# A change to a kernel

A Trainium2 kernel in raw Bass for eight cores. Each change is traced through the code before it is run; then its result is given, and at the end why.

## The inputs

From the reference program:

~~~python
D_MODEL = 2048
BATCH = 8
SEQ = 2048
DEPTH = 1
HEAD_DIM = 128
N_HEADS_SB = 8
N_HEADS_FOX = 8
D_SB = N_HEADS_SB * HEAD_DIM
D_FOX = N_HEADS_FOX * HEAD_DIM
D_FF = -(-8 * D_MODEL // (3 * 256)) * 256
Q_BLOCK = 128
RMS_EPS = 1e-6
SPLIT_SIZES = (D_SB, D_SB, D_SB, D_FOX, D_FOX, D_FOX, N_HEADS_FOX, D_MODEL, D_MODEL)
SPLIT_POINTS = (D_SB, 2 * D_SB, 3 * D_SB,
                3 * D_SB + D_FOX, 3 * D_SB + 2 * D_FOX, 3 * D_SB + 3 * D_FOX,
                3 * D_SB + 3 * D_FOX + N_HEADS_FOX,
                3 * D_SB + 3 * D_FOX + N_HEADS_FOX + D_MODEL)
D_IN = 3 * D_SB + 3 * D_FOX + N_HEADS_FOX + 2 * D_MODEL
kernel_name = "hybrid_stickbreak_forgetting_gated_block"
def setup_inputs(seed: int = 0) -> dict:
    key = jax.random.key(seed)
    ks = jax.random.split(key, 14)
    f32 = jnp.float32
    def dense(k, fan_in, fan_out):
        return jax.random.normal(k, (DEPTH, fan_in, fan_out), f32) * (fan_in ** -0.5)
    def gain(k):
        return 1.0 + 0.02 * jax.random.normal(k, (DEPTH, D_MODEL), f32)
    return {
        "x": jax.random.normal(ks[0], (BATCH, SEQ, D_MODEL), f32),
        "norm_mix_pre": gain(ks[1]),
        "norm_mix_post": gain(ks[2]),
        "w_in": dense(ks[3], D_MODEL, D_IN),
        "b_forget": 3.0 + 0.1 * jax.random.normal(ks[4], (DEPTH, N_HEADS_FOX), f32),
        "w_branch_sb": dense(ks[5], D_SB, D_MODEL),
        "w_branch_fox": dense(ks[6], D_FOX, D_MODEL),
        "w_out": dense(ks[7], D_MODEL, D_MODEL),
        "norm_ffn_pre": gain(ks[8]),
        "norm_ffn_post": gain(ks[9]),
        "w_ffn_gate": dense(ks[10], D_MODEL, D_FF),
        "w_ffn_up": dense(ks[11], D_MODEL, D_FF),
        "w_ffn_down": dense(ks[12], D_FF, D_MODEL),
    }
~~~

## The kernel

This version passes the check below. Parts that the changes do not touch are left out, as marked.

~~~python
import numpy as np
import ml_dtypes
from contextlib import ExitStack
import concourse.bass as bass
import concourse.mybir as mybir
from concourse.bass_utils import run_bass_kernel_spmd
F32 = mybir.dt.float32
BF16 = mybir.dt.bfloat16
AF = mybir.ActivationFunctionType
ALU = mybir.AluOpType
D = 2048
S = 2048
NH = 8
DH = 128
DFF = 5632
DIN = 10248
KC = D // 128
FC = DFF // 128
NB = S // 128
NCH = S // 512
EPS = 1e-6
SCALE = DH ** -0.5
COL_F = 6144
COL_GSB = 6152
COL_GFX = 8200
EPOCH = 30000
class Res:
    __slots__ = ("name", "w", "rs")
    def __init__(self, name):
        self.name = name
        self.w = None
        self.rs = {}
class DSem:
    __slots__ = ("sem", "count")
    def __init__(self, sem):
        self.sem = sem
        self.count = 0
class Eng:
    def __init__(self, kb, name):
        self.kb = kb
        self.name = name
        self.sem = kb.new_sem("e_" + name)
        self.own_sems = {self.sem}
        self.count = 0
        self.waited = {}
        self.prog = []
    def wait(self, ev):
        sem, val = ev
        if self.waited.get(sem, 0) >= val:
            return
        self.prog.append(("w", sem, val))
        self.waited[sem] = val
    def tick(self):
        if self.count >= EPOCH:
            self.sem = self.kb.new_sem("e_" + self.name)
            self.own_sems.add(self.sem)
            self.count = 0
        self.count += 1
        return (self.sem, self.count)
    def replay(self, eng):
        for it in self.prog:
            if it[0] == "w":
                eng.wait_ge(it[1], it[2])
            else:
                _, calls, sem, inc = it
# ... lines 66 to 72 left out
class KB:
    def __init__(self, nc, stack):
        self.nc = nc
        self.stack = stack
        self.nsem = 0
        self.pe = Eng(self, "pe")
        self.act = Eng(self, "act")
        self.dve = Eng(self, "dve")
        self.pool = Eng(self, "pool")
        self.sp = Eng(self, "sp")
    def new_sem(self, name):
        self.nsem += 1
        return self.stack.enter_context(self.nc.semaphore(f"{name}_{self.nsem}"))
    def dsem(self, name):
        return DSem(self.new_sem("d_" + name))
    @staticmethod
    def _deps(reads, writes):
        evs = []
        for r in reads:
            if r.w is not None:
                evs.append(r.w)
        for r in writes:
            if r.w is not None:
                evs.append(r.w)
            for s, v in r.rs.items():
                evs.append((s, v))
        return evs
    @staticmethod
    def _commit(ev, reads, writes):
        s, v = ev
        for r in reads:
            if r.rs.get(s, 0) < v:
                r.rs[s] = v
        for r in writes:
            r.w = ev
            r.rs = {}
    def op(self, E, meth, kw, reads=(), writes=()):
        return self.group(E, [(meth, kw)], reads, writes)
    def group(self, E, calls, reads=(), writes=()):
        for ev in self._deps(reads, writes):
            if E is self.pe and ev[0] in E.own_sems:
                continue
            E.wait(ev)
        ev = E.tick()
        E.prog.append(("o", list(calls), ev[0], 1))
        self._commit(ev, reads, writes)
        return ev
    def dma(self, Q, ds, out, in_, reads=(), writes=()):
        return self.dma_multi(Q, ds, [(out, in_)], reads, writes)
    def dma_multi(self, Q, ds, pairs, reads=(), writes=()):
        for ev in self._deps(reads, writes):
            Q.wait(ev)
        Q.prog.append(("o", [("dma_start", dict(out=o, in_=i)) for o, i in pairs], ds.sem, 16))
        ds.count += 16 * len(pairs)
        ev = (ds.sem, ds.count)
        self._commit(ev, reads, writes)
        return ev
class Alloc:
    BASE = 16512
    LIMIT = 16512 + 212736
    def __init__(self, nc):
        self.nc = nc
        self.top = self.BASE
        self.n = 0
        self.live = []
        self.dead = []
    def mark(self):
        return self.top
    def release(self, m):
        keep = []
        for it in self.live:
            (self.dead if it[0] >= m else keep).append(it)
        self.live = keep
        self.top = m
    def kill(self, res):
        keep = []
        for it in self.live:
            (self.dead if it[2] is res else keep).append(it)
        self.live = keep
    def register(self, off, end, res):
        for (o, e, r) in self.dead:
            if o < end and off < e:
                evs = list(r.rs.items())
                if r.w is not None:
                    evs.append(r.w)
                for s_, v in evs:
                    if res.rs.get(s_, 0) < v:
                        res.rs[s_] = v
        self.live.append((off, end, res))
    def alloc(self, name, shape, dtype):
        nbytes = int(np.prod(shape[1:])) * (2 if dtype == BF16 else 4)
        off = (self.top + 63) // 64 * 64
        assert off + nbytes <= self.LIMIT, f"SBUF overflow allocating {name}: {off + nbytes - self.LIMIT} over"
        self.top = off + nbytes
        self.last_off = off
        self.last_end = off + nbytes
        self.n += 1
        return self.nc.alloc_sbuf_tensor_at(f"{name}_{self.n}", shape, dtype, offset=off)
class Filler:
    def __init__(self, items, nticks):
        self.items = list(items)
        self.left = max(1, nticks)
        self.credit = 0.0
    def tick(self, w=1):
        if self.items:
            self.credit += len(self.items) * min(1.0, w / max(1, self.left))
        self.left -= w
        while self.credit >= 1.0 - 1e-9 and self.items:
            self.items.pop(0)()
            self.credit -= 1.0
    def burst(self, k):
        for _ in range(k):
            if self.items:
                self.items.pop(0)()
    def flush(self):
        while self.items:
            self.items.pop(0)()
class Slot:
    def __init__(self, kb, name, shape, dtype, dma=False):
        self.t = kb.al.alloc(name, shape, dtype)
        self.r = Res(name)
        kb.al.register(kb.al.last_off, kb.al.last_end, self.r)
        self.ds = kb.dsem(name) if dma else None
        self.kb = kb
        self.name = name
        self.off = kb.al.last_off
    def view(self, shape, dtype):
        kb = self.kb
        kb.al.n += 1
        return kb.nc.alloc_sbuf_tensor_at(f"{self.name}_v{kb.al.n}", shape, dtype, offset=self.off)
class WStream:
    def __init__(self, kb, stage, q):
        self.kb = kb
        self.stage = list(stage)
        self.q = q
        self.ahead = 1
        self.far = 1
        self.hold = False
        self.ce = kb.dve
        self.items = []
# ... lines 213 to 215 left out
        self.nu = 0
    def add(self, src, dst, own=False):
        self.items.append((src, dst, own))
    def queue(self, q):
        self.q = q
        for sl in self.stage:
            sl.ds = self.kb.dsem(sl.name)
    def load(self):
        sl = self.stage[self.turn % len(self.stage)]
        self.turn += 1
        src = self.items[len(self.at)][0]
        self.kb.dma(self.q, sl.ds, sl.t[:, :, :].rearrange("p a b -> p (a b)"),
                    src.rearrange("p a b -> p (a b)"), writes=[sl.r])
        self.at.append(sl)
    def pump(self):
        kb = self.kb
        while self.nc < len(self.items):
            src, dst, own = self.items[self.nc]
            if self.nc >= self.nu + (self.far if own else self.ahead):
                break
            if len(self.at) == self.nc:
                self.load()
            sl = self.at[self.nc]
            kb.op(self.ce, "tensor_copy", dict(out=dst.t[:, :, :].rearrange("p a b -> p (a b)"),
                                              in_=sl.t[:, :, :].rearrange("p a b -> p (a b)")),
                  reads=[sl.r], writes=[dst.r])
            self.nc += 1
        while not self.hold and len(self.at) < min(len(self.items), self.nc + len(self.stage)):
            self.load()
    def use(self):
        dst = self.items[self.nu][1]
        self.nu += 1
        self.pump()
        return dst
def build_nc(debug=None, upto=99):
    nc = bass.Bass("TRN2", target_bir_lowering=False)
    G = {}
    G["wqkv_t"] = nc.dram_tensor("wqkv_t", [48, 128, KC, 128], F32, kind="ExternalInput").ap()
    G["wf_t"] = nc.dram_tensor("wf_t", [128, KC, 8], F32, kind="ExternalInput").ap()
    G["wg_t"] = nc.dram_tensor("wg_t", [32, 128, KC, 128], F32, kind="ExternalInput").ap()
    G["wb_t"] = nc.dram_tensor("wb_t", [KC, 128, 2 * NH, 128], F32, kind="ExternalInput").ap()
    G["wo_t"] = nc.dram_tensor("wo_t", [16, 128, 4, 512], F32, kind="ExternalInput").ap()
    G["wfg_t"] = nc.dram_tensor("wfg_t", [FC, 128, KC, 128], F32, kind="ExternalInput").ap()
    G["wfu_t"] = nc.dram_tensor("wfu_t", [FC, 128, KC, 128], F32, kind="ExternalInput").ap()
    G["wfd_t"] = nc.dram_tensor("wfd_t", [44, 128, 4, 512], F32, kind="ExternalInput").ap()
    G["bf_d"] = nc.dram_tensor("bfg", [128, 128], F32, kind="ExternalInput").ap()
    G["cbf_d"] = nc.dram_tensor("cbf", [128, 3 * 128], BF16, kind="ExternalInput").ap()
    G["cf_d"] = nc.dram_tensor("cf32", [128, 4 * 128 + 1], F32, kind="ExternalInput").ap()
    G["x"] = nc.dram_tensor("x", [S, D], F32, kind="ExternalInput").ap()
    G["grow"] = nc.dram_tensor("grow", [4, 128, D], F32, kind="ExternalInput").ap()
    G["out"] = nc.dram_tensor("out", [S, D], F32, kind="ExternalOutput").ap()
    G["OTs"] = nc.dram_tensor("OTs", [2 * NH, DH, S], BF16).ap()
    G["Ls"] = nc.dram_tensor("Ls", [NH, NB, 128], F32).ap()
    G["mixs"] = nc.dram_tensor("mixs", [S, D], F32).ap()
    G["hs"] = nc.dram_tensor("hs", [S, D], F32).ap()
    G["u2s"] = nc.dram_tensor("u2s", [S, D], BF16).ap()
    G["ffs"] = nc.dram_tensor("ffs", [S, D], F32).ap()
    G["dbg"] = None
    if debug is not None:
        G["dbg"] = {k: nc.dram_tensor("dbg_" + k, shp, dt, kind="ExternalOutput").ap()
                    for k, (shp, dt) in debug.items()}
    with ExitStack() as top:
        arena = top.enter_context(nc.sbuf_tensor("arena", [128, 212736], mybir.dt.uint8))
        kb = KB(nc, top)
        kb.al = Alloc(nc)
        banks = []
        pairs = []
        for i in range(4):
            t = top.enter_context(nc.psum_tensor(f"ps{i}", [128, 1024], F32))
# ... lines 285 to 290 left out
            def _(e):
                kb.sp.replay(e)
            @block.tensor
            def _(e):
                kb.pe.replay(e)
            @block.scalar
            def _(e):
                kb.act.replay(e)
            @block.vector
            def _(e):
                kb.dve.replay(e)
            @block.gpsimd
            def _(e):
                kb.pool.replay(e)
    return nc
def _emit(nc, kb, banks, pairs, G, upto):
    PE, ACT, DVE, POOL, SP = kb.pe, kb.act, kb.dve, kb.pool, kb.sp
    al = kb.al
    wqkv_t, wf_t, wg_t, wb_t, wo_t = G["wqkv_t"], G["wf_t"], G["wg_t"], G["wb_t"], G["wo_t"]
# ... lines 310 to 317 left out
    kb.dma(SP, cbf.ds, cbf.t[:, :], cbf_d, writes=[cbf.r])
    def small_loads():
        kb.dma(SP, bfg.ds, bfg.t[:, :], bf_d, writes=[bfg.r])
        kb.dma(SP, wf32.ds, wf32.t[:, :, :], wf_t, writes=[wf32.r])
# ... lines 322 to 338 left out
    wbf = [Slot(kb, f"wbf{i}", [128, KC, 128], BF16) for i in range(4)]
# ... lines 340 to 344 left out
    uTr = [Res(f"uT_{i}") for i in range(NB)]
    uTr[0], uTr[8] = uTh[0].r, uTh[1].r
# ... lines 347 to 349 left out
    uTg = [Res(f"uTg_{i}") for i in range(NB)]
    for i in range(NB):
        kb.al.live.append((uTh[i // 8].off, uTh[i // 8].off + KC * S, uTg[i]))
    m_att = al.mark()
    def uTs(k, a, b):
        hf = a // 1024
        return uTh[hf].t[:, k, a - hf * 1024:b - hf * 1024]
    def dump(name, src_ap, src_res, dst_ap=None):
        if dbg is None or name not in dbg:
            return
        ds = kb.dsem("dbg" + name)
        ev = kb.dma(SP, ds, dbg[name] if dst_ap is None else dst_ap, src_ap, reads=[src_res])
        final_events.append(ev)
    def finish():
        for ev in final_events:
            SP.wait(ev)
    def mk_qkv(par):
        q_ = Slot(kb, f"qT{par}", [128, S], BF16)
        k_ = Slot(kb, f"kT{par}", [128, S], BF16)
        v_ = Slot(kb, f"V{par}", [128, NB, 128], BF16)
        return (q_, k_, v_)
    m_q = al.mark()
    al.top = al.LIMIT - 6 * S
    qkv = [mk_qkv(0)]
    al.top = m_q
    al.LIMIT -= 6 * S
    NXS = 5
# ... lines 377 to 386 left out
    def xload(i):
        kb.dma(SP, xs[i % NXS].ds, xs[i % NXS].t[:, :], xn[i * 128:(i + 1) * 128, :], writes=[xs[i % NXS].r])
    def front_block(i):
        x, u = xs[i % NXS], ut[i % 2]
        kb.op(ACT, "activation", dict(out=sqj.t[:, :], in_=x.t[:, :], func=AF.Square, accum_out=rs1.t[:, i:i + 1]),
              reads=[x.r], writes=[sqj.r, rs1r[i]])
        kb.op(ACT, "activation", dict(out=rs1.t[:, 16 + i:17 + i], in_=rs1.t[:, i:i + 1], func=AF.Ln, scale=1.0 / D,
                                      bias=eps_f), reads=[cf.r], writes=[rs1r[i]])
        kb.op(ACT, "activation", dict(out=rs1.t[:, 32 + i:33 + i], in_=rs1.t[:, 16 + i:17 + i], func=AF.Exp, scale=-0.5),
              writes=[rs1r[i]])
        kb.op(DVE, "scalar_tensor_tensor", dict(out=u.t[:, :], in0=x.t[:, :], scalar=rs1.t[:, 32 + i:33 + i],
                                                in1=g1.t[:, :], op0=ALU.mult, op1=ALU.mult),
              reads=[x.r, rs1r[i], g1.r], writes=[u.r])
        if i + NXS < NB:
            xload(i + NXS)
    def front_turn(i):
        u = ut[i % 2]
        hf, c0 = i // 8, (i % 8) * 128
        for g in range(2):
            bt, br_ = banks[(2, 3, 6, 7)[2 * (i % 2) + g]]
            btb = bt[:, :].bitcast(BF16)
            kb.group(PE, [("transpose", dict(out=btb[:, k * 128:(k + 1) * 128],
                                             in_=u.t[:, (8 * g + k) * 128:(8 * g + k + 1) * 128],
                                             identity=ident_bf)) for k in range(8)],
                     reads=[u.r, cbf.r], writes=[br_])
            src = btb[:, 0:1024].rearrange("p (a b) -> p a b", b=128)
            dst = uTh[hf].t[:, 8 * g:8 * g + 8, c0:c0 + 128]
            if g == 0:
                kb.op(ACT, "activation", dict(out=dst, in_=src, func=AF.Copy), writes=[br_, uTr[i]])
            else:
                kb.op(DVE, "tensor_copy", dict(out=dst, in_=src), writes=[br_, uTg[i]])
    bF, rF = banks[4]
    def f_block(blk):
        calls = [("matmul", dict(out=bF[:, blk:128:NB], lhsT=uTs(k, blk * 128, (blk + 1) * 128),
                                 rhs=wfb.t[:, k, :], start=(k == 0), stop=(k == KC - 1))) for k in range(KC)]
        kb.group(PE, calls, reads=[uTr[blk], uTg[blk], wfb.r], writes=[rF])
    evq = []
    clock = {"t": 0, "row": 0, "step": 0, "defer": False}
    def run_evq(bank=None, before=1 << 30):
        for it in list(evq):
            if it[2] < before and (bank is None or it[0] == bank):
                evq.remove(it)
                it[1]()
    def take_bank(i):
        run_evq(bank=i)
        return banks[i]
    def defer(bank, fn):
        if clock["defer"]:
            evq.append((bank, fn, clock["step"]))
        else:
            fn()
    def copy_out(bank, dst, src, sc, wr):
        if clock["defer"]:
            evq.append((bank, lambda: kb.op(ACT, "activation", dict(out=dst, in_=src, func=AF.Copy, scale=sc), writes=wr),
                        clock["step"]))
        else:
            kb.op(DVE, "tensor_scalar", dict(out=dst, in0=src, scalar1=sc, scalar2=None, op0=ALU.mult), writes=wr)
    def at(off, *a, **kw):
        sv = al.top
        al.top = off
        sl = Slot(kb, *a, **kw)
        assert sl.off == off
        al.top = sv
        return sl
# ... lines 451 to 466 left out
        def g1_():
            i_ = cnt["p"] % 2
            bt, br_ = take_bank(i_)
            cnt["p"] += 1
            kb.op(PE, "matmul", dict(out=bt[:, 0:128], lhsT=zf.t[:, :], rhs=tri_f, start=True, stop=True),
                  reads=[zf.r, cf.r], writes=[br_])
            copy_out(i_, za.t[:, :], bt[:, 0:128], 1.0, [br_, za.r])
            gt["i"] = i_
        def g2_():
            run_evq(bank=gt["i"])
            i_ = cnt["p"] % 2
            bt, br_ = take_bank(i_)
            cnt["p"] += 1
            kb.op(PE, "matmul", dict(out=bt[:, 0:128], lhsT=pre_f, rhs=za.t[:, :], start=True, stop=True),
                  reads=[za.r, cf.r], writes=[br_])
            copy_out(i_, mx.t[:, 0:1], bt[:, 127:128], 1.0, [br_, mx.r])
            gt["i"] = i_
        def g3_():
            run_evq(bank=gt["i"])
            kb.op(DVE, "tensor_scalar", dict(out=cumL.t[:, :], in0=za.t[:, :], scalar1=mx.t[:, 0:1], scalar2=None,
                                             op0=ALU.add), reads=[za.r, mx.r], writes=[cumL.r])
            kb.dma(POOL, cumL.ds, Ls.rearrange("h b t -> (h b) t"), cumL.t[:, :], reads=[cumL.r], writes=[L_res])
        return g0, [g1_, g2_, g3_]
    L_res = Res("Ls")
    def proj_items(par, w3=None):
        qT, kT, V = qkv[par]
        got = {}
        def wsl(j):
            if w3 is not None:
                return w3[j]
            if j not in got:
                got[j] = ws.use()
            return got[j]
        def qk_item(j, dst, tc, sc):
            st_ = {}
            def half(a):
                def f():
                    w = wsl(j)
                    if a == 0:
                        st_["i"] = cnt["p"] % 2
                        st_["b"] = take_bank(st_["i"])
                        cnt["p"] += 1
                    bt, br_ = st_["b"]
                    kb.group(PE, [("matmul", dict(out=bt[:, :], lhsT=w.t[:, k, :],
                                                  rhs=uTs(k, tc * 512, (tc + 1) * 512),
                                                  start=(k == 0), stop=(k == KC - 1))) for k in range(8 * a, 8 * a + 8)],
                             reads=[w.r] + uTr[4 * tc:4 * tc + 4] + uTg[4 * tc:4 * tc + 4], writes=[br_])
                    if a == 1:
                        copy_out(st_["i"], dst.t[:, tc * 512:(tc + 1) * 512], bt[:, :], sc, [br_, dst.r])
                return f
            return [half(0), half(1)]
        def v_item(g):
            st_ = {}
            def half(a):
                def f():
                    w = wsl(2)
                    if a == 0:
                        st_["i"] = cnt["p"] % 2
                        st_["b"] = take_bank(st_["i"])
                        cnt["p"] += 1
                    bt, br_ = st_["b"]
                    calls = []
                    for j in (2 * a, 2 * a + 1):
                        blk = 4 * g + j
                        calls += [("matmul", dict(out=bt[:, j * 128:(j + 1) * 128], lhsT=uTs(k, blk * 128, (blk + 1) * 128),
                                                  rhs=w.t[:, k, :], start=(k == 0), stop=(k == KC - 1))) for k in range(KC)]
                    kb.group(PE, calls, reads=[w.r] + uTr[4 * g:4 * g + 4] + uTg[4 * g:4 * g + 4], writes=[br_])
                    if a == 1:
                        copy_out(st_["i"], V.t[:, 4 * g:4 * g + 4, :].rearrange("p a b -> p (a b)"), bt[:, :], 1.0,
                                 [br_, V.r])
                return f
            return [half(0), half(1)]
        kits = sum([qk_item(0, kT, tc, 1.0) for tc in range(NCH)], [])
        qits = sum([qk_item(1, qT, tc, SCALE) for tc in range(NCH)], [])
        vits = sum([v_item(g) for g in range(NCH)], [])
        return kits, qits, vits
    ws = WStream(kb, wst + [wsx], SP)
    ws.ahead = 3
    ws.hold = True
    for hh in range(2 * NH):
        br_, h_ = divmod(hh, NH)
        for j in (1, 0, 2):
            ws.add(wqkv_t[br_ * 24 + j * 8 + h_], wbf[len(ws.items) % 4])
    xload(0)
    kb.dma(SP, g1.ds, g1.t[:, :], grow[0], writes=[g1.r])
    for i in range(1, 4):
        xload(i)
    small_loads()
    for _ in range(3):
        ws.load()
    ws.stage.pop()
    ws.turn = 0
    ws.ce = POOL
    ws.pump()
    ws.ce = DVE
    xload(4)
    kits = qits = vits = None
    todo = []
    kb.op(POOL, "memset", dict(ap=Pr.t[:, :], constant=1.0), writes=[Pr.r])
    kb.op(DVE, "memset", dict(ap=rs1.t[:, 63:64], constant=1.0), writes=[rs1.r])
    kb.op(ACT, "activation", dict(out=rs1.t[:, 63:64], in_=rs1.t[:, 63:64], func=AF.Exp, scale=-0.5), writes=[rs1.r])
    front_block(0)
    for i in range(NB):
        if i + 1 < NB:
            front_block(i + 1)
        front_turn(i)
        if i == 2:
            kb.op(DVE, "tensor_copy", dict(out=wfb.t[:, :, :], in_=wf32.t[:, :, :]), reads=[wf32.r], writes=[wfb.r])
            ws.ahead = 0
            kits, qits, vits = proj_items(0, [ws.use() for _ in range(3)])
        if i == 11:
            ws.hold = False
            ws.pump()
        if i == 14:
            ws.ahead = 1
            ws.pump()
        for it in todo[:3]:
            it()
        del todo[:3]
        if i % 4 == 3:
            tc = i // 4
            todo += [lambda b_=b_: f_block(b_) for b_ in range(4 * tc, 4 * tc + 4)]
            todo += kits[2 * tc:2 * tc + 2] + vits[2 * tc:2 * tc + 2] + qits[2 * tc:2 * tc + 2]
            if i == 3:
                for it in todo:
                    it()
                todo = []
    for it in todo:
        it()
    al.release(m_q)
    Ost = [Slot(kb, f"Ost{i}", [128, 512], BF16, dma=True) for i in range(2)]
    qkv.append(mk_qkv(1))
    WT1 = Slot(kb, "WT1", [128, 16, 512], BF16)
    WT = [WT0, WT1]
    WTr = [[WT[e].r] + [Res(f"WT{e}_{r}") for r in range(1, 4)] for e in range(2)]
    for e in range(2):
        for r_ in WTr[e][1:]:
            kb.al.register(WT[e].off, WT[e].off + (12 + 4 * e) * 1024, r_)
    Wr = [Slot(kb, f"W{i}", [128, S], BF16, dma=True) for i in range(4)]
    WrH = [[w_.r, Res(f"W{i}h")] for i, w_ in enumerate(Wr)]
    for i, w_ in enumerate(Wr):
        kb.al.register(w_.off, w_.off + 2 * S, WrH[i][1])
    fx = {"past8": False, "Lhi": Slot(kb, "Lhi", [128, 1024], F32, dma=True),
          "Llo": [Slot(kb, f"Llo{i}", [128, 1024], F32, dma=True) for i in range(2)]}
    m_row = al.mark()
    g0_, gits = gate_items()
    g0_()
    ws.queue(POOL)
    ws.ahead = 2
    ws.pump()
    kp = [Slot(kb, f"kp{i}", [128, S], F32) for i in range(2)]
    def fox_setup():
        al.release(m_row)
        fx["lg"] = [Slot(kb, f"lg{i}", [128, S], F32) for i in range(2)]
    def loadL(h, part):
        if h >= NH:
            return
        sl = fx["Lhi"] if part else fx["Llo"][h % 2]
        src = Ls[h:h + 1, 8 * part:8 * part + 8, :].rearrange("h b t -> h (b t)").broadcast_to([128, 1024])
        kb.dma(POOL, sl.ds, sl.t[:, :], src, reads=[L_res], writes=[sl.r])
    pieces = []
    for hx in range(2 * NH):
# ... lines 629 to 635 left out
    G_ = len(pieces)
    zp = [pairs[1], pairs[2]]
    pvq = []
    late = []
    LAG = 6500
    def Zp(g):
        hx, i, a, b, last = pieces[g]
        qT, kT, V = qkv[hx % 2]
# ... lines 644 to 653 left out
        kb.group(PE, calls, reads=[qT.r, kT.r, cbf.r], writes=rs)
    def turn(hx, i, row):
# ... lines 656 to 661 left out
        for ev in kb._deps(rd, wr):
            SP.wait(ev)
        SP.prog.append(("o", [("dma_start_transpose", dict(out=WT[e].t[:, 0:i + 1, r * 128:(r + 1) * 128],
                                                           in_=w.t[:, 0:(i + 1) * 128]))], ds.sem, 16))
# ... lines 666 to 671 left out
    def PV(hx, c, b0, st_):
        e = c % 2
        V = qkv[hx % 2][2]
# ... lines 675 to 687 left out
            def ev():
                kb.op(ACT, "activation", dict(out=ost.t[:, :], in_=bO[:, :], func=AF.Copy), writes=[rO, ost.r])
                kb.dma(POOL, ost.ds, OTs[hx, :, c * 512:(c + 1) * 512], ost.t[:, :], reads=[ost.r], writes=[OT_res[hx][c]])
            defer(st_["i"], ev)
    def X_sb(g):
# ... lines 693 to 699 left out
        kb.op(ACT, "activation", dict(out=w_.t[:, a:b], in_=t[:, 0:b - a], func=AF.Sigmoid),
              writes=rs + [wh[1 if a else 0]])
        if last:
            kb.op(DVE, "tensor_tensor_scan", dict(out=Pr.t[:, n - 2::-1], data0=k_.t[:, n - 1:0:-1],
                                                  data1=k_.t[:, n - 1:0:-1], initial=1.0, op0=ALU.mult, op1=ALU.min),
                  reads=[k_.r], writes=[Pr.r])
            kb.op(DVE, "tensor_tensor", dict(out=w_.t[:, 0:n], in0=w_.t[:, 0:n], in1=Pr.t[:, 0:n], op=ALU.mult),
                  reads=[Pr.r], writes=wh)
            turn(hx, i, row)
            clock["row"] += 1
    def X_fox(g):
        hx, i, a, b, last = pieces[g]
        h = hx - NH
        t, rs = zp[g % 2]
        row = clock["row"]
        lg, w_, wh = fx["lg"][row % 2], Wr[row % 4], WrH[row % 4]
        n = 128 * (i + 1)
        p = row % 2
        L = fx["Lhi"] if a else fx["Llo"][h % 2]
        kb.op(DVE, "tensor_tensor", dict(out=lg.t[:, a:b], in0=t[:, 0:b - a], in1=L.t[:, 0:b - a], op=ALU.add),
              reads=[L.r], writes=rs + [lg.r])
        if not last:
            return
        nm = mx.t[:, p * 8 + 2:p * 8 + 3]
        kb.op(DVE, "tensor_reduce", dict(out=nm, in_=lg.t[:, 0:n], axis=mybir.AxisListType.X, op=ALU.max, negate=True),
              reads=[lg.r], writes=[mxr[p]])
        den = mx.t[:, p * 8 + 3:p * 8 + 4]
        kb.op(ACT, "activation", dict(out=w_.t[:, 0:n], in_=lg.t[:, 0:n], func=AF.Exp, bias=nm, accum_out=den),
              reads=[lg.r, mxr[p]], writes=wh + [dnr[p]])
        if late:
            late.pop(0)()
        def norm(row=row, den=den, p=p, n=n, w_=w_, wh=wh, hx=hx, i=i):
            rc = mx.t[:, p * 8 + 4:p * 8 + 5]
            kb.op(DVE, "reciprocal", dict(out=rc, in_=den), reads=[dnr[p]], writes=[rcr[p]])
            kb.op(ACT, "activation", dict(out=w_.t[:, 0:n], in_=w_.t[:, 0:n], func=AF.Copy, scale=rc),
                  reads=[rcr[p]], writes=wh)
            turn(hx, i, row)
        late.append(norm)
        clock["row"] += 1
        if i == 8:
            loadL(h + 1, 1)
            fx["past8"] = True
        if h == NH - 1 and i == 7:
            for s_ in fx["lg"]:
                al.kill(s_.r)
            ot_early(range(4, 9))
        if h == NH - 1 and i == 5:
            assert not any(p_[2] == 1 for p_ in pvq)
            for r_ in WTr[1]:
                al.kill(r_)
# ... lines 750 to 755 left out
    def weight(g):
        hx, i, a, b, last = pieces[g]
        return b - a + 300
    sgT = []
    gseq = [(0, 0), (0, 1), (1, 0), (1, 1), (2, 0)]
    OTo = [m_att + 1024 * k_ for k_ in (22, 24, 26, 28, 62, 64, 70, 72, 74, 16, 18, 20, 54, 56, 58, 60)]
    OTt = {}
    def ot_load(h, hf):
        kb.dma(POOL, OTt[h].ds, OTt[h].t[:, :], OTs[h, :, hf * 1024:(hf + 1) * 1024],
               reads=[OT_res[h][2 * hf + i] for i in range(2)], writes=[OTt[h].r])
    def ot_early(hs):
        for h in hs:
            OTt[h] = at(OTo[h], f"OT{h}", [128, 1024], BF16, dma=True)
        for h in hs:
            ot_load(h, 0)
# ... lines 771 to 784 left out
    def gate_pre_items(gi):
        st_ = {}
        out_ = []
        for tc in range(2):
            for a in range(2):
                def f(tc=tc, a=a):
                    if not sgT:
                        pre_gates()
                    if gi == 4 and len(sgT) == 8:
                        assert fx["past8"]
                        al.kill(fx["Lhi"].r)
                        for i_ in range(2):
                            sgT.append(at(fx["Lhi"].off + 2048 * i_, f"sg{8 + i_}", [128, 512], F32))
                    if tc == 0 and a == 0:
                        st_["w"] = ws.use()
                    w = st_["w"]
                    if a == 0:
                        st_["i"] = cnt["p"] % 2
                        st_["b"] = take_bank(st_["i"])
                        cnt["p"] += 1
                    bt, br_ = st_["b"]
                    kb.group(PE, [("matmul", dict(out=bt[:, :], lhsT=w.t[:, k, :], rhs=uTs(k, tc * 512, (tc + 1) * 512),
                                                  start=(k == 0), stop=(k == KC - 1))) for k in range(8 * a, 8 * a + 8)],
                             reads=[w.r] + uTr[4 * tc:4 * tc + 4] + uTg[4 * tc:4 * tc + 4], writes=[br_])
                    if a == 1:
                        sg = sgT[2 * gi + tc]
                        defer(st_["i"], lambda: kb.op(ACT, "activation", dict(out=sg.t[:, :], in_=bt[:, :], func=AF.Copy),
                                                      writes=[br_, sg.r]))
                out_.append(f)
        return out_
    def new_filler(hx):
        items = []
        if hx + 1 < 2 * NH:
            k_, q_, v_ = proj_items((hx + 1) % 2)
            items = k_ + q_ + v_
        else:
            items = [lambda: None] * 4 + sum([gate_pre_items(gi) for gi in range(len(gseq))], [])
        if hx == 0:
            items[16:16] = [gits[2]]
            items[12:12] = [gits[1]]
            items[8:8] = [gits[0]]
        if hx == 2 * NH - 2:
            for n_, (c, j) in enumerate(gseq + [(2, 1)]):
                ws.add(wg_t[c + j * KC], wbf[n_ % 4])
        return Filler(items, 24 * 300 + 17408)
    filler = new_filler(0)
    filler.burst(1)
    Zp(0)
    Zp(1)
    clock["defer"] = True
    for g in range(G_):
        hx = pieces[g][0]
        clock["step"] = g
        if hx == NH and pieces[g][1] == NB - 1 and pieces[g][2]:
            fox_setup()
        if g == 30:
            loadL(0, 1)
            loadL(0, 0)
            loadL(1, 0)
        if hx < NH:
            X_sb(g)
            run_evq(before=g)
        else:
            run_evq(before=g)
            X_fox(g)
        if g + 2 < G_:
            if pieces[g + 2][0] != pieces[g + 1][0]:
                filler.flush()
                run_evq()
                filler = new_filler(pieces[g + 2][0])
            filler.tick(weight(g + 2))
            Zp(g + 2)
        clock["t"] += weight(g)
        if pvq and pvq[0][0] <= clock["t"]:
            pvq.pop(0)[1]()
    filler.flush()
    for f_ in late:
        f_()
    while pvq:
        pvq.pop(0)[1]()
    run_evq()
    clock["defer"] = False
    al.release(m_att)
    al.LIMIT += 6 * S
    if upto <= 3:
        return finish()
    TH = 1024
    TB = TH // 128
    mix_res = [[Res(f"mix{t}_{n}") for n in range(4)] for t in range(NB)]
    ff_res = [[Res(f"ff{t}_{n}") for n in range(4)] for t in range(NB)]
    h_res = [Res(f"h{t}") for t in range(NB)]
    u2_res = [Res(f"u2{t}") for t in range(NB)]
    nofill = Filler([], 1)
    mK = al.mark()
    for r_ in (WT0.r, Pr.r) + tuple(WTr[0]):
        al.kill(r_)
    al.top = mX
    ws.stage.append(Slot(kb, "wst2", [128, KC, 128], F32, dma=True))
    ws.turn = 2
    ring = wbf + [Slot(kb, f"wbf{4 + i}", [128, KC, 128], BF16) for i in range(2)]
    al.top = mK
    ws.queue(SP)
    ws.hold = True
    back = []
    for hf in range(2):
        for c in range(KC + 2):
            back += [wg_t[c + j * KC] for j in range(2) if c < KC] + ([wb_t[c - 2]] if c >= 2 else [])
        back += [wo_t[i] for i in range(16)]
    for hf in range(2):
        for f in range(FC):
            back += [wfg_t[f], wfu_t[f]]
        back += [wfd_t[i] for i in range(44 if hf == 0 else 33)]
    for n_, src in enumerate(back):
        if n_ >= 6:
            ws.add(src, ring[(2, 4, 5, 3, 0, 1)[n_ % 6]])
    def rstd_cols(src, dst, c0, c1, fresh):
        kb.op(ACT, "activation", dict(out=dst.t[:, c0:c1], in_=src, func=AF.Ln, scale=1.0 / D, bias=eps_f),
              reads=[cf.r] + fresh, writes=[dst.r])
        kb.op(ACT, "activation", dict(out=dst.t[:, c0:c1], in_=dst.t[:, c0:c1], func=AF.Exp, scale=-0.5),
              writes=[dst.r])
    def load_grow(i):
        g_ = Slot(kb, f"grow{i}", [128, D], F32, dma=True)
        kb.dma(POOL, g_.ds, g_.t[:, :], grow[i], writes=[g_.r])
        return g_
    def P5(hf, filler, pre):
        t0 = hf * TH
        sg = list(pre)
        if not pre:
            sg = [at(al.LIMIT - 6 * S + 2048 * i, f"sg{i}", [128, 512], F32) for i in range(6)]
            sg += [at(m_att + 1024 * k_, "sgm", [128, 512], F32) for k_ in (50, 52, 46, 48)]
        sg += [at(m_att + 1024 * k_, "sgm", [128, 512], F32) for k_ in (66, 68)]
        for h in range(2 * NH):
            if not (pre and h < 9):
                if hf == 0:
                    OTt[h] = at(OTo[h], f"OT{h}", [128, 1024], BF16, dma=True)
                ot_load(h, hf)
        for s_ in pre:
            kb.op(ACT, "activation", dict(out=s_.t[:, :], in_=s_.t[:, :], func=AF.Sigmoid), writes=[s_.r])
        def tile(c, j, tc):
            return sg[(4 * c + 2 * j + tc) % 12]
        def gate(c, j):
            w = ws.use()
            for tc in range(2):
                bt, br_ = banks[2 * j + tc]
                tsl = (t0 + tc * 512, t0 + (tc + 1) * 512)
                kb.group(PE, [("matmul", dict(out=bt[:, :], lhsT=w.t[:, k, :], rhs=uTs(k, *tsl),
                                              start=(k == 0), stop=(k == KC - 1))) for k in range(KC)],
                         reads=[w.r, uTh[hf].r], writes=[br_])
                s_ = tile(c, j, tc)
                kb.op(ACT, "activation", dict(out=s_.t[:, :], in_=bt[:, :], func=AF.Sigmoid), writes=[br_, s_.r])
        def branch(c):
            w = ws.use()
            for j in range(2):
                for tc in range(2):
                    hsl = slice(tc * 512, (tc + 1) * 512)
                    bt, br_ = banks[4 + 2 * j + tc]
                    s_ = tile(c, j, tc)
                    kb.group(PE, [("matmul", dict(out=bt[:, :], lhsT=w.t[:, j * NH + k, :],
                                                  rhs=OTt[j * NH + k].t[:, hsl],
                                                  start=(k == 0), stop=(k == NH - 1))) for k in range(NH)],
                             reads=[w.r] + [OTt[j * NH + k].r for k in range(NH)], writes=[br_])
                    kb.op(DVE, "tensor_tensor", dict(out=s_.t[:, :], in0=bt[:, :], in1=s_.t[:, :],
                                                     op=ALU.mult), writes=[br_, s_.r])
                    if j == 1:
                        s0 = tile(c, 0, tc)
                        kb.op(POOL, "tensor_tensor", dict(out=Mg[c // 4].t[:, c % 4, hsl], in0=s0.t[:, :], in1=s_.t[:, :],
                                                          op=ALU.add), reads=[s0.r, s_.r], writes=[Mg[c // 4].r])
            filler.tick()
        for c in range(KC + 2):
            for j in range(2):
                if c < KC and not (pre and (c, j) in gseq):
                    gate(c, j)
            if pre and c == 2:
                ws.hold = False
                ws.ahead = 4
            if c >= 2:
                branch(c - 2)
        filler.flush()
    def evac(hf, tb, n, gt, st, junk, col, dram, res):
        bt, br_ = banks[tb]
        kb.op(DVE, "tensor_tensor", dict(out=st.t[:, :], in0=bt[:, :], in1=gt.t[:, n * 512:(n + 1) * 512], op=ALU.mult),
              reads=[gt.r], writes=[br_, st.r])
        kb.op(ACT, "activation", dict(out=junk.t[:, :], in_=bt[:, :], func=AF.Square,
                                      accum_out=ssum.t[:, col:col + 1]), writes=[br_, junk.r, ssum.r])
        if dram is not None:
            t_ = hf * TB + tb
            kb.dma(POOL, st.ds, dram[t_ * 128:(t_ + 1) * 128, n * 512:(n + 1) * 512], st.t[:, :],
                   reads=[st.r], writes=[res[t_][n]])
    NST = 5
    def OUTP(hf, lhs, lr, ng, gt, dram, res, rcol, mid, nchunks=4, buf=None):
        st, junk = buf or ([Slot(kb, f"ost{i}", [128, 512], F32, dma=True) for i in range(NST)],
                           Slot(kb, "junk", [128, 512], BF16))
        cnt_ = 0
        for n in range(nchunks):
            for g in range(ng):
                w = ws.use()
                for tb in range(TB):
                    bt, br_ = banks[tb]
                    kb.group(PE, [("matmul", dict(out=bt[:, :], lhsT=lhs(g, k)[:, tb * 128:(tb + 1) * 128],
                                                  rhs=w.t[:, :, :].rearrange("p a b -> p (a b)")[:, k * 512:(k + 1) * 512],
                                                  start=(g == 0 and k == 0), stop=(g == ng - 1 and k == 3)))
                                  for k in range(4)], reads=[w.r, lr[g]], writes=[br_])
                    if g == ng - 1:
# ... lines 988 to 990 left out
        if nchunks == 4:
            kb.op(DVE, "tensor_reduce", dict(out=rst.t[:, 56:64], in_=ssum.t[:, 0:32].rearrange("p (a b) -> p a b", b=4),
                                             axis=mybir.AxisListType.X, op=ALU.add), reads=[ssum.r], writes=[rst.r])
            rstd_cols(rst.t[:, 56:64], rst, rcol, rcol + 8, [])
        return st, junk
# ... lines 996 to 1002 left out
        items = []
# ... lines 1004 to 1006 left out
            def load():
                kb.dma(POOL, hb.ds, hb.t[:, :], mixs[rows, :], reads=mix_res[t_], writes=[hb.r])
                kb.dma(POOL, xb.ds, xb.t[:, :], xn[rows, :], writes=[xb.r])
            def work():
                kb.op(DVE, "scalar_tensor_tensor", dict(out=hb.t[:, :], in0=hb.t[:, :], scalar=rst.t[:, rcol + tb:rcol + tb + 1],
                                                        in1=xb.t[:, :], op0=ALU.mult, op1=ALU.add),
                      reads=[rst.r, xb.r], writes=[hb.r])
                kb.op(ACT, "activation", dict(out=ub[:, :], in_=hb.t[:, :], func=AF.Square, accum_out=st1.t[:, 0:1]),
                      reads=[hb.r], writes=[xb.r, st1.r])
                kb.dma(POOL, hb.ds, hs[rows, :], hb.t[:, :], reads=[hb.r], writes=[h_res[t_]])
                rstd_cols(st1.t[:, 0:1], st1, 1, 2, [])
                kb.op(DVE, "scalar_tensor_tensor", dict(out=ub[:, :], in0=hb.t[:, :], scalar=st1.t[:, 1:2],
                                                        in1=g2.t[:, :], op0=ALU.mult, op1=ALU.mult),
                      reads=[hb.r, st1.r, g2.r], writes=[xb.r])
                kb.dma(POOL, us, u2s[rows, :], ub[:, :], reads=[xb.r], writes=[u2_res[t_]])
# ... lines 1022 to 1026 left out
    def load_u2T(hf, tb, u2T, u2Tr):
        t_ = hf * TB + tb
        for ev in kb._deps([u2_res[t_]], [u2Tr[tb]]):
            SP.wait(ev)
        ds = tsem[tb]
        SP.prog.append(("o", [("dma_start_transpose", dict(out=u2T.t[:, :, tb * 128:(tb + 1) * 128],
                                                           in_=u2s[t_ * 128:(t_ + 1) * 128, :]))], ds.sem, 16))
        ds.count += 16
        kb._commit((ds.sem, ds.count), [u2_res[t_]], [u2Tr[tb]])
    def GATEUP(hf, u2T, u2Tr, aT, Ar, filler):
        sg = [Slot(kb, f"sg{i}", [128, 512], F32) for i in range(2)]
        for f in range(FC):
# ... lines 1039 to 1061 left out
        items = []
        def mk(tb):
            t_ = hf * TB + tb
            rows = slice(t_ * 128, (t_ + 1) * 128)
            def load():
                kb.dma(POOL, fb.ds, fb.t[:, :], ffs[rows, :], reads=ff_res[t_], writes=[fb.r])
                kb.dma(POOL, hb.ds, hb.t[:, :], hs[rows, :], reads=[h_res[t_]], writes=[hb.r])
            def work():
                kb.op(DVE, "scalar_tensor_tensor", dict(out=fb.t[:, :], in0=fb.t[:, :], scalar=rst.t[:, rcol + tb:rcol + tb + 1],
                                                        in1=hb.t[:, :], op0=ALU.mult, op1=ALU.add),
                      reads=[rst.r, hb.r], writes=[fb.r])
                final_events.append(kb.dma(POOL, fb.ds, out[rows, :], fb.t[:, :], reads=[fb.r]))
            return [load, work]
# ... lines 1075 to 1077 left out
    def nomid(n, g):
        return None
# ... lines 1080 to 1104 left out
    def mid1(n, g):
        if 4 * n + g in turns:
            load_u2T(0, turns.index(4 * n + g), u2T, u2Tr)
    turns = (1, 3, 5, 7, 9, 11, 12, 13)
    for m_ in Mg:
# ... lines 1110 to 1120 left out
    def mid2(n, g):
        if n >= 1 and g in (2, 5, 8):
            k = (n - 1) * 3 + g // 3
            if k < TB:
                load_u2T(1, k, u2T, u2Tr)
# ... lines 1126 to 1139 left out
    def mid3(n, g):
        if n == 2:
            ws.far = 4 + g
# ... lines 1143 to 1156 left out
    def lastload(tb):
        t_ = TB + tb
        rows = slice(t_ * 128, (t_ + 1) * 128)
        f_, h_ = fb[tb % 3], hb[tb % 3]
        kb.dma(POOL, h_.ds, h_.t[:, :], hs[rows, :], reads=[h_res[t_]], writes=[h_.r])
        kb.dma(POOL, f_.ds, f_.t[:, 0:1536], ffs[rows, 0:1536], reads=ff_res[t_][0:3], writes=fq[tb % 3])
# ... lines 1163 to 1170 left out
        bt, br_ = banks[tb]
# ... lines 1172 to 1198 left out
    before = (j // NB == s // NB) & (j % NB < s % NB)
# ... lines 1200 to 1203 left out
def make_in_maps(inputs, cores):
# ... lines 1205 to 1209 left out
    def tiles(w):
        w = np.asarray(w, np.float32)
        K_, N_ = w.shape
        return np.ascontiguousarray(w.reshape(K_ // 128, 128, N_ // 128, 128).transpose(2, 1, 0, 3))
    def wide(w):
        w = np.asarray(w, np.float32)
        K_, N_ = w.shape
        t = w.reshape(K_ // 512, 4, 128, N_ // 512, 512).transpose(3, 0, 2, 1, 4)
        return np.ascontiguousarray(t.reshape(-1, 128, 4, 512))
# ... lines 1219 to 1240 left out
def kernel(**inputs):
    nc = build_nc()
    in_maps = make_in_maps(inputs, list(range(8)))
    res = run_bass_kernel_spmd(nc, in_maps, core_ids=list(range(8)))
    out = np.stack([np.asarray(r["out"], np.float32) for r in res.results])
    return out
~~~

## The check

Each version is built for the chip and then run in the instruction-level simulator with its race detector on. The run must end, and the outputs must be finite and agree with the reference within bounds. A version can fail by a data race, a semaphore race, a deadlock, NaN or inf, wrong values, a read of memory that it has not written, or a refusal by the build. The simulator fills memory that was never written with NaN and refuses most reads of bytes that still belong to an earlier tile.

## Change 1, to the kernel above

~~~diff
--- before.py
+++ after.py
@@ -540,6 +540,23 @@
         qits = sum([qk_item(1, qT, tc, SCALE) for tc in range(NCH)], [])
         vits = sum([v_item(g) for g in range(NCH)], [])
         return kits, qits, vits
+    def front_items(w3):
+        qT, kT, V = qkv[0]
+        def qk(i, b, w, dst, sc):
+            bt, br_ = banks[b]
+            kb.group(PE, [("matmul", dict(out=bt[:, i % 4 * 128:(i % 4 + 1) * 128], lhsT=w.t[:, k, :],
+                                          rhs=uTs(k, i * 128, (i + 1) * 128), start=(k == 0), stop=(k == KC - 1)))
+                          for k in range(KC)], reads=[w.r, uTr[i], uTg[i]], writes=[br_])
+            if i % 4 == 3:
+                copy_out(b, dst.t[:, (i - 3) * 128:(i + 1) * 128], bt[:, :], sc, [br_, dst.r])
+        def v(i):
+            bt, br_ = banks[1]
+            kb.group(PE, [("matmul", dict(out=bt[:, i % 4 * 128:(i % 4 + 1) * 128], lhsT=uTs(k, i * 128, (i + 1) * 128),
+                                          rhs=w3[2].t[:, k, :], start=(k == 0), stop=(k == KC - 1)))
+                          for k in range(KC)], reads=[w3[2].r, uTr[i], uTg[i]], writes=[br_])
+            if i % 4 == 3:
+                copy_out(1, V.t[:, i - 3:i + 1, :].rearrange("p a b -> p (a b)"), bt[:, :], 1.0, [br_, V.r])
+        return {"K": lambda i: qk(i, 0, w3[0], kT, 1.0), "Q": lambda i: qk(i, 5, w3[1], qT, SCALE), "V": v, "F": f_block}
     ws = WStream(kb, wst + [wsx], SP)
     ws.ahead = 3
     ws.hold = True
@@ -549,10 +566,9 @@
             ws.add(wqkv_t[br_ * 24 + j * 8 + h_], wbf[len(ws.items) % 4])
     xload(0)
     kb.dma(SP, g1.ds, g1.t[:, :], grow[0], writes=[g1.r])
+    small_loads()
     for i in range(1, 4):
         xload(i)
-    small_loads()
-    for _ in range(3):
         ws.load()
     ws.stage.pop()
     ws.turn = 0
@@ -560,39 +576,37 @@
     ws.pump()
     ws.ce = DVE
     xload(4)
-    kits = qits = vits = None
-    todo = []
+    ws.ahead = 0
+    fi = front_items([ws.use() for _ in range(3)])
     kb.op(POOL, "memset", dict(ap=Pr.t[:, :], constant=1.0), writes=[Pr.r])
     kb.op(DVE, "memset", dict(ap=rs1.t[:, 63:64], constant=1.0), writes=[rs1.r])
     kb.op(ACT, "activation", dict(out=rs1.t[:, 63:64], in_=rs1.t[:, 63:64], func=AF.Exp, scale=-0.5), writes=[rs1.r])
+    FSEQ = {1: "K0 F0 K1 F1", 2: "Q0 Q1 K2 F2 Q2", 3: "V0 V1 V2 K3 F3 Q3"}
+    todo = []
+    for i in range(4, NB):
+        todo += [f"{n_}{i}" for n_ in "KFQV"]
+    todo = ["V3"] + todo
     front_block(0)
     for i in range(NB):
         if i + 1 < NB:
             front_block(i + 1)
         front_turn(i)
-        if i == 2:
+        if i == 0:
             kb.op(DVE, "tensor_copy", dict(out=wfb.t[:, :, :], in_=wf32.t[:, :, :]), reads=[wf32.r], writes=[wfb.r])
-            ws.ahead = 0
-            kits, qits, vits = proj_items(0, [ws.use() for _ in range(3)])
         if i == 11:
             ws.hold = False
             ws.pump()
         if i == 14:
             ws.ahead = 1
             ws.pump()
-        for it in todo[:3]:
-            it()
-        del todo[:3]
-        if i % 4 == 3:
-            tc = i // 4
-            todo += [lambda b_=b_: f_block(b_) for b_ in range(4 * tc, 4 * tc + 4)]
-            todo += kits[2 * tc:2 * tc + 2] + vits[2 * tc:2 * tc + 2] + qits[2 * tc:2 * tc + 2]
-            if i == 3:
-                for it in todo:
-                    it()
-                todo = []
-    for it in todo:
-        it()
+        if i < 4:
+            its = FSEQ.get(i, "").split()
+        else:
+            m_ = todo.index(f"V{i}") + 1 - min(i - 3, 4)
+            its = todo[:m_] if i < NB - 1 else todo
+            del todo[:len(its)]
+        for it in list(its):
+            fi[it[0]](int(it[1:]))
     al.release(m_q)
     Ost = [Slot(kb, f"Ost{i}", [128, 512], BF16, dma=True) for i in range(2)]
     qkv.append(mk_qkv(1))
@@ -718,6 +732,9 @@
         L = fx["Lhi"] if a else fx["Llo"][h % 2]
         kb.op(DVE, "tensor_tensor", dict(out=lg.t[:, a:b], in0=t[:, 0:b - a], in1=L.t[:, 0:b - a], op=ALU.add),
               reads=[L.r], writes=rs + [lg.r])
+        head_end = i == NB - 1
+        if late and head_end:
+            late.pop(0)()
         if not last:
             return
         nm = mx.t[:, p * 8 + 2:p * 8 + 3]
@@ -812,6 +829,7 @@
                                                       writes=[br_, sg.r]))
                 out_.append(f)
         return out_
+    tail_items = []
     def new_filler(hx):
         items = []
         if hx + 1 < 2 * NH:
@@ -819,6 +837,8 @@
             items = k_ + q_ + v_
         else:
             items = [lambda: None] * 4 + sum([gate_pre_items(gi) for gi in range(len(gseq))], [])
+            tail_items.extend(items[-4:])
+            items = items[:-4]
         if hx == 0:
             items[16:16] = [gits[2]]
             items[12:12] = [gits[1]]
@@ -826,6 +846,8 @@
         if hx == 2 * NH - 2:
             for n_, (c, j) in enumerate(gseq + [(2, 1)]):
                 ws.add(wg_t[c + j * KC], wbf[n_ % 4])
+            ws.add(wb_t[0], wbf[2])
+            ws.add(wb_t[1], wbf[3])
         return Filler(items, 24 * 300 + 17408)
     filler = new_filler(0)
     filler.burst(1)
@@ -860,8 +882,11 @@
     filler.flush()
     for f_ in late:
         f_()
-    while pvq:
+    while len(pvq) > 1:
         pvq.pop(0)[1]()
+    for it in tail_items:
+        it()
+    pvq.pop(0)[1]()
     run_evq()
     clock["defer"] = False
     al.release(m_att)
@@ -883,7 +908,6 @@
     ws.turn = 2
     ring = wbf + [Slot(kb, f"wbf{4 + i}", [128, KC, 128], BF16) for i in range(2)]
     al.top = mK
-    ws.queue(SP)
     ws.hold = True
     back = []
     for hf in range(2):
@@ -894,9 +918,10 @@
         for f in range(FC):
             back += [wfg_t[f], wfu_t[f]]
         back += [wfd_t[i] for i in range(44 if hf == 0 else 33)]
+    back.insert(7, back.pop(9))
     for n_, src in enumerate(back):
-        if n_ >= 6:
-            ws.add(src, ring[(2, 4, 5, 3, 0, 1)[n_ % 6]])
+        if n_ >= 8:
+            ws.add(src, ring[(n_ + 2) % 6])
     def rstd_cols(src, dst, c0, c1, fresh):
         kb.op(ACT, "activation", dict(out=dst.t[:, c0:c1], in_=src, func=AF.Ln, scale=1.0 / D, bias=eps_f),
               reads=[cf.r] + fresh, writes=[dst.r])
@@ -932,9 +957,9 @@
                          reads=[w.r, uTh[hf].r], writes=[br_])
                 s_ = tile(c, j, tc)
                 kb.op(ACT, "activation", dict(out=s_.t[:, :], in_=bt[:, :], func=AF.Sigmoid), writes=[br_, s_.r])
-        def branch(c):
-            w = ws.use()
-            for j in range(2):
+        def branch(c, w=None, js=(0, 1)):
+            w = w or ws.use()
+            for j in js:
                 for tc in range(2):
                     hsl = slice(tc * 512, (tc + 1) * 512)
                     bt, br_ = banks[4 + 2 * j + tc]
@@ -949,15 +974,23 @@
                         s0 = tile(c, 0, tc)
                         kb.op(POOL, "tensor_tensor", dict(out=Mg[c // 4].t[:, c % 4, hsl], in0=s0.t[:, :], in1=s_.t[:, :],
                                                           op=ALU.add), reads=[s0.r, s_.r], writes=[Mg[c // 4].r])
-            filler.tick()
-        for c in range(KC + 2):
+            if 1 in js:
+                filler.tick()
+        if pre:
+            gate(2, 1)
+            w01 = [ws.use(), ws.use()]
             for j in range(2):
-                if c < KC and not (pre and (c, j) in gseq):
+                for c in range(2):
+                    branch(c, w01[c], (j,))
+            ws.queue(SP)
+            ws.hold = False
+            ws.ahead = 4
+            ws.pump()
+        for c in range(3 if pre else 0, KC + 2):
+            for j in range(2):
+                if c < KC:
                     gate(c, j)
-            if pre and c == 2:
-                ws.hold = False
-                ws.ahead = 4
-            if c >= 2:
+            if c >= (4 if pre else 2):
                 branch(c - 2)
         filler.flush()
     def evac(hf, tb, n, gt, st, junk, col, dram, res):
~~~

### Trace

**Step 1. The hunks in order.**
- `front_items` is new. It makes per-block K (bank 0), Q (bank 5), V (bank 1) and F (bank 4) groups on `qkv[0]`.
- `small_loads()` moves ahead of `xload(1)`, and the three `ws.load()` calls interleave with `xload(1..3)`.
- `ws.ahead = 0` and the three `ws.use()` calls move before the front loop.
- The front loop's work list becomes `FSEQ` for i<4 and `todo` slices after that. The `wfb` cast moves to i==0.
- `X_fox` pops `late` early when i == 15.
- `new_filler` splits off the last four gate items as `tail_items`, and adds `wb_t[0]`→`wbf[2]` and `wb_t[1]`→`wbf[3]`.
- The tail items run before the last `pvq` entry.
- `ws.queue(SP)` moves into P5. `back` is reordered, and the ring index becomes `(n_+2)%6` from n_=8.
- `branch` takes `w` and `js`, and P5's first chunks are reordered.

**Step 2. Weight loads at the front.** Are the right tiles in `w3`? The items are added for `j in (1, 0, 2)`, so item 0 is K, item 1 is Q and item 2 is V, in wbf0, wbf1 and wbf2. Three loads fill three stages. `ws.pump()` with ahead 3 copies items 0..2 on POOL. With ahead 0, three uses give nu=3=nc, and `hold` stops further loads. `fi` maps K to `w3[0]`, Q to `w3[1]` and V to `w3[2]`, which agrees. The cast of `wf32` waits on its DMA through `reads=[wf32.r]`, and F0 first runs at i=1, after the cast is emitted.

**Step 3. PSUM use in `front_items`.** Does a later `start` in bank 0 harm an earlier block? Blocks 0..3 take columns 0..127, 128..255, 256..383 and 384..511. Each runs all 16 k before the next block in that bank begins. The Trainium skill's PSUM page says that the first-matmul flag clears bits over the bank and not data, so finished columns stay. The DVE evacuation lists `br_` as a write, and so does the next PE group, so they are ordered. The transposes use banks 2, 3, 6 and 7, apart from 0, 1, 4 and 5.

**Step 4. The work list by hand.** The question is whether every block of K, F, Q and V is issued.
- i=1: K0 F0 K1 F1. i=2: Q0 Q1 K2 F2 Q2. i=3: V0 V1 V2 K3 F3 Q3.
- i=4: todo = V3 K4 F4 Q4 V4 …. The index of V4 is 4, so m_ = 4+1−1 = 4 and V3 K4 F4 Q4 run.
- i=5: todo begins V4 K5 F5 Q5 V5, m_ = 4+1−2 = 3, so V4 K5 F5 run.
- i=6: m_ = 5+1−3 = 3, so Q5 V5 K6 run.
- i=7: m_ = 6+1−4 = 3, so F6 Q6 V6 run.
- i=8: todo begins K7, m_ = 7+1−4 = 4, so K7 F7 Q7 V7 run.
- From there each trip runs block i−1, and i=14 runs K13 F13 Q13 V13.
- i=15 starts with eight entries, K14 through V15.

**Step 5. The last trip.** The line is `its = todo[:m_] if i < NB - 1 else todo`. For i=15 the condition is false, so `its` is the list `todo` itself and not a slice of it. Next comes `del todo[:len(its)]`, which is `del todo[:8]` and empties that same object. Then `for it in list(its):` copies an already empty list. Does the `list(...)` rescue it? No, because the copy is taken after the deletion. No later line drains `todo`, since the old trailing `for it in todo` was removed. The eight items K14 F14 Q14 V14 K15 F15 Q15 V15 are never emitted.

**Step 6. What stays unwritten.** `copy_out` for K, Q and V fires only at `i % 4 == 3`. The call for i=15 would have written `kT` and `qT` columns 1536..2047 and `V` blocks 12..15. None of these is written for head 0. In bank 4, `f_block` writes `bF[:, blk:128:NB]`, so columns 14, 30, …, 126 and 15, 31, …, 127 are never written. No other printed writer of that bank precedes the gate work.

**Step 7. Who reads them.** `g0_()` runs right after the loop. Its body is left out, so its exact read of bank 4 is not claimed. `Zp(0)` is certain to be emitted. `gseq` and `fox_setup` do not feed head 0, and head 0's buffers are written only by `fi`, because `new_filler(0)` projects head 1. Head 0's rows 12..15 need `qT` from column 1536, and their causal range covers the matching `kT` and `V`. Those bytes hold the NaN fill. Res tracking has `kT.r` and `qT.r` committed by the earlier chunks, so no wait is missing and nothing hangs. NaN passes through the matmul and the sigmoid into W, and on to the output.

**Step 8. `X_fox` early pop.** At i=15, row 15 has pieces with `last` both false and true. If `late` holds the previous head's `norm`, it runs once, and later pops are guarded by `if late`. `norm` binds its values as defaults. No fault shows in the printed lines.

**Step 9. Stream order at the tail.** The items after the 48 are five gseq gates, (2,1), wb0 and wb1, placed in wbf 0,1,2,3,0,1,2,3. `back.insert(7, back.pop(9))` gives wb0, wb1, wg3, wg19, wg4, wg20, wb2. P5 uses gate(2,1), wb0, wb1, gate 3 twice, gate 4 twice, then wb2, so the orders agree. From n_=8 the ring goes 4, 5, 0, 1, 2, 3. With ahead 4, at most five consecutive items are alive on six slots. Item 55 sits in stage 0 and item 56 loads into `wst2` at turn 2. Item 57 reuses stage 0 after the copy of 55, through `sl.r`. `queue(SP)` gives fresh semaphores before the first SP load.

**Step 10. Tail items and P5 tiles.** PV's bank choice lies in omitted lines, so an overlap of the tail gates with an open PV group cannot be decided. The tiles `(4c+2j+tc)%12` for c=3 reuse 0..3 after branch(0). Those for c=5 reuse 8..11 after branch(2). Both are clean.

**Step 11. Weighing.** The alias at i=15 is certain on every schedule, and everything else examined closes or is unseen. The root is operands never written. The simulator does not stop on them as foreign tile bytes, because that region belongs to `qkv[0]` and bank 4. It supplies NaN, so the forecast is a non-finite value on the way, in the forget-gate work or in head 0's first scores. A report as an unwritten read is the close second.

Verdict before the run: it produces NaN or inf (chance of passing: 3 in 100).

### Result

The version read memory that it had not written, or went out of bounds.

~~~text
RuntimeError: Attempt to read data for psum tensor ps2 (id: 3) accessed memory that's partially uninitialized
~~~

## Trying a fix

Step 5 of the trace found this fault: at i=15 `its` is `todo` itself, so the `del` empties it and K14 to V15 are never emitted. The message's ps2 (id: 3) holds banks[4], where step 6 leaves columns of `bF` for blocks 14 and 15 unwritten; the read is likely in `g0_()`.

~~~diff
--- before.py
+++ after.py
@@ -604,5 +604,5 @@
         else:
             m_ = todo.index(f"V{i}") + 1 - min(i - 3, 4)
-            its = todo[:m_] if i < NB - 1 else todo
+            its = todo[:m_] if i < NB - 1 else todo[:]
             del todo[:len(its)]
         for it in list(its):
~~~

A slice is a new list, so the deletion leaves its eight items in place and K14 through V15 run, filling bank 4 and the last chunks of `qT`, `kT` and `V`. Nothing is left in `todo`, and no space or count changes. The risk is a second fault behind this one: the tail gates sharing banks with the last PV group, whose bank choice is left out, or the reordered weight stream in P5. Chance of passing: 77 in 100.

The patched version passed the check.

The pass confirms that a separate list cures the fault: the eight items now run before `g0_()` and `Zp(0)`. It adds no wait, gives up nothing of the change, and no second fault showed; the patched version was not run on a chip. The one run does not prove any hunk alone. That `g0_()` was the refused reader, and that bank 4 lies in `ps2`, stay guesses at left-out lines. The printed lines show no other place to mend.

## Why change 1 failed

The deciding rule is plain Python list aliasing, seen in the code: a conditional that yields `todo` yields the same object, and a `del` on it empties every name bound to it, while a slice is a new list. Before the change these lines were protected: the loop ran `todo[:3]` before `del todo[:3]`, and the trailing `for it in todo` drained what was left.

A chip would be harmed. The 16 gate columns, the last 512 columns of head 0's `kT` and `qT`, and `V` blocks 12..15 would be whatever was there before. The Trainium skill's PSUM page says that PSUM data persists across executes and that nothing resets it within a process; `kT`, `qT` and `V` lie in SBUF. The results would most likely be wrong without an error (not run).

The trace in hindsight. The cause was right and step 5 decided it; the stated form of the failure was not. Step 11's "It supplies NaN, so the forecast is a non-finite value" is false: the simulator refused the read as partially uninitialized. Step 11 had ranked that as "the close second".

Step 7 put the certain reader at `Zp(0)` and head 0's late rows; the refused read was of a PSUM tensor, likely bank 4, whose gap step 6 had counted correctly. Its "NaN passes through the matmul" was not seen in a run. Its claim about rows 12..15 leans on the omitted piece list.

The patched version keeps the hunks of steps 8 to 10 and passed, so none of them fails the check. Step 10's PV bank choice rested on left-out lines.

To carry over. When a drained work list is rewritten with slices, check whether any branch binds the list itself before a `del` on it, and count the items issued on the last trip. Then follow the missing ones to the first reader, PSUM included.
